# A change to a kernel

A Trainium2 kernel in raw Bass. Each change is traced through the code before it is run; then its result is given, and at the end why.

## The inputs

From the reference program:

~~~python
D_MODEL = 1024
BATCH = 1
SEQ = 1024
DEPTH = 2
GRID_W = 64
CTX_LEN = 256
EPS = 1e-6
Q_BLOCK = 128
ROPE_THETA = 10000.0
F32 = jnp.float32
POOL_WINDOWS = (2, 4, 8, 16)
POOL_GROUP = D_MODEL // 8
POOL_WIDTH = POOL_GROUP * len(POOL_WINDOWS)
DIFF_HEADS = 4
DIFF_HEAD_DIM = 64
DIFF_V_DIM = 2 * DIFF_HEAD_DIM
DIFF_QK_WIDTH = DIFF_HEADS * 2 * DIFF_HEAD_DIM
DIFF_WIDTH = DIFF_HEADS * DIFF_V_DIM
AB_IN_WIDTH = POOL_WIDTH + 2 * DIFF_QK_WIDTH + DIFF_WIDTH
AB_OUT_WIDTH = POOL_WIDTH + DIFF_WIDTH
MLA_HEADS = 16
MLA_NOPE = 64
MLA_ROPE = 32
MLA_QK = MLA_NOPE + MLA_ROPE
MLA_V = 64
MLA_Q_RANK = 384
MLA_KV_RANK = 256
FFN_HIDDEN = -(-(8 * D_MODEL) // (3 * 256)) * 256
N_AB = (DEPTH + 1) // 2
N_MLA = DEPTH // 2
kernel_name = "hybrid_pool_diffattn_mla_prefix_dit"
~~~

The reference program's inputs, by name, type and shape:

~~~text
x: float32 [1, 1024, 1024]
c: float32 [1, 1024]
ctx: float32 [1, 256, 1024]
c_ctx: float32 [1024]
mod_w: float32 [2, 1024, 6144]
mod_b: float32 [2, 6144]
norm_mix_g: float32 [2, 1024]
norm_ffn_g: float32 [2, 1024]
ffn_w_gate: float32 [2, 1024, 2816]
ffn_w_up: float32 [2, 1024, 2816]
ffn_w_down: float32 [2, 2816, 1024]
ab_w_in: float32 [1, 1024, 2048]
ab_w_out: float32 [1, 1024, 1024]
pool_w: float32 [1, 4, 128, 128]
pool_scale: float32 [1, 512]
diff_q_norm_g: float32 [1, 64]
diff_k_norm_g: float32 [1, 64]
diff_lam_q1: float32 [1, 64]
diff_lam_k1: float32 [1, 64]
diff_lam_q2: float32 [1, 64]
diff_lam_k2: float32 [1, 64]
diff_subln_g: float32 [1, 128]
mla_w_dq: float32 [1, 1024, 384]
mla_q_lat_g: float32 [1, 384]
mla_w_uq: float32 [1, 384, 1536]
mla_w_dkv: float32 [1, 1024, 288]
mla_kv_lat_g: float32 [1, 256]
mla_w_ukv: float32 [1, 256, 2048]
mla_q_norm_g: float32 [1, 96]
mla_k_norm_g: float32 [1, 96]
mla_w_out: float32 [1, 1024, 1024]
~~~

## The kernel

This version passes the check below. Parts that the changes do not touch are left out, as marked.

~~~python
from contextlib import ExitStack
import numpy as np
import concourse.bass as bass
from concourse import mybir
F32 = mybir.dt.float32
F32R = mybir.dt.float32r
ALU = mybir.AluOpType
ACT = mybir.ActivationFunctionType
AX = mybir.AxisListType
D = 1024
KT = D // 128
LAT, CTX = 1024, 256
T = LAT + CTX
DEPTH = 2
# ... lines 15 to 18 left out
HEADS1, NOPE, ROPE, VD1 = 16, 64, 32, 64
QK1 = NOPE + ROPE
Q_RANK, KV_RANK = 384, 256
# ... lines 22 to 26 left out
BANK = 512
CHUNKS = ((0, 512), (512, 512), (1024, 256))
RANGES = ((0, LAT, 0), (LAT, T, 1))
TT = T // 128
QT = LAT // 128
# ... lines 32 to 41 left out
class Piece:
    def __init__(self, stream, slots, iters):
        self.slots, self.iters, self.n0, self.uses0 = slots, iters, stream.n, list(stream.uses)
        stream.n += len(slots) * iters
        for s in slots:
            stream.uses[s] += iters
    def number(self, i, j):
        return i * len(self.slots) + (self.n0 + j)
    def filled(self, i, j):
        s = self.slots[j]
        return i * (16 * self.slots.count(s)) + 16 * (self.uses0[s] + self.slots[:j].count(s) + 1)
# ... lines 53 to 55 left out
RING = 3
class Env:
    def __init__(self, nc, dram):
        self.nc, self.dram = nc, dram
        self.live, self.clearing = [], []
    def sbuf(self, ctx):
        return lambda name, shape, dt: ctx.enter_context(self.nc.sbuf_tensor(name, shape, dt))
# ... lines 63 to 66 left out
        def sem(name):
            self.live.append(self.nc.alloc_semaphore(name=name))
            return self.live[-1]
# ... lines 70 to 73 left out
def each(eng, n):
    return eng.Fori(0, n)
def load_block(e, sp, p, i, j, src):
    sp.wait_ge(e.split_done, p.number(i, j) + 1)
    s = p.slots[j]
    sp.dma_start(e.raw[:, s, 0:src.shape[1]], src).then_inc(e.raw_full[s], 16)
def settle_pool(e):
    e.nc.gpsimd.tensor_tensor(e.spare[:, 0:1], e.ident[:, 0:1], e.ident[:, 0:1], ALU.mult)
def settle_pe(e, col):
    e.nc.tensor.matmul(e.ps[:, col:col + 1], e.ident[:], e.ident[:, 0:1], start=True, stop=True)
def split_block(e, pool, p, i, j, n):
    nc, s, num = e.nc, p.slots[j], p.number(i, j)
    pool.wait_ge(e.raw_full[s], p.filled(i, j))
    pool.wait_ge(e.w_used, num + 1)
    settle_pool(e)
    nc.gpsimd.tensor_scalar(e.whi[:, s, 0:n], e.raw[:, s, 0:n], 1.0, None, ALU.mult).then_inc(e.split_hi, 1)
    pool.wait_ge(e.split_hi, num + 1)
    nc.gpsimd.tensor_tensor(e.wlo[:, s, 0:n], e.raw[:, s, 0:n], e.whi[:, s, 0:n].bitcast(F32),
                            ALU.subtract).then_inc(e.split_done, 1)
def block_ready(e, pe, p, i, j):
    pe.wait_ge(e.split_done, p.number(i, j) + 1 + RING)
def block_used(e, eng, p, i, j):
    eng.wait_ge(e.w_used, p.number(i, j) + 1 + RING)
def free_at_start(eng, counts):
    for s, n in counts:
        eng.sem_inc(s, n)
# ... lines 100 to 107 left out
def weight_pairs(e, s, m, acts, kt=KT):
    w = lambda buf, k: buf[:, s, k * m:(k + 1) * m]
    return [(w(e.whi, k), w(e.wlo, k), *acts(k)) for k in range(kt)]
def modulation(e, mod_w):
    nc = e.nc
    with ExitStack() as ctx:
        sb, sem = e.phase(ctx)
# ... lines 115 to 123 left out
        iters = DEPTH * 12 // 3
# ... lines 125 to 218 left out
def norm(e, name, src, groups, width, gain, shift, hi, lo, ranges, load=None):
    nc = e.nc
    n_tok = ranges[-1][1]
    tt = n_tok // 128
    G = len(groups)
    order = [(g, k) for g, ks in enumerate(groups) for k in ks]
    nt = len(order)
    with ExitStack() as ctx:
        sb, sem = e.phase(ctx)
        sq = sb(f"{name}_sq", [128, 2, n_tok], F32)
        acc = sb(f"{name}_acc", [128, 2, n_tok], F32)
        rms = sb(f"{name}_rms", [128, G * tt], F32)
        rstd = sb(f"{name}_rstd", [128, G * tt], F32)
        tmp = sb(f"{name}_tmp", [128, 2, n_tok], F32)
        s = {x: sem(f"{name}_{x}") for x in ("in", "sq", "acc", "sum", "rms", "rstd", "bc", "tmp", "hi", "lo")}
        with nc.Block() as block:
# ... lines 235 to 240 left out
            def _(act):
# ... lines 242 to 248 left out
                nc.scalar.activation(rms[:], e.ps[:, 7 * BANK:7 * BANK + G * tt], ACT.Sqrt,
                                     bias=e.eps[:, 0:1], scale=1.0 / width).then_inc(s["rms"], 1)
# ... lines 251 to 319 left out
def project0(e, stream, ahi, alo):
    nc = e.nc
    S = e.scratch
    p = Piece(stream, [0, 1, 2, 3], HEADS0)
    with ExitStack() as ctx:
        sb, sem = e.phase(ctx)
        e.rings(ctx)
        cos, sin = sb("cos0", [128, LAT], F32), sb("sin0", [128, LAT], F32)
        sq = sb("p0_sq", [128, T], F32)
        xg = sb("p0_xg", [128, 2, T], F32)
        xs = sb("p0_xs", [128, 2, LAT], F32)
        rot = sb("p0_rot", [128, 2, T], F32)
        qh = sb("p0_hi", [128, 1, T], F32R)
        ql = sb("p0_lo", [128, 1, T], F32R)
        vt = sb("p0_vt", [128, T], F32)
        vs = sb("p0_vs", [128, TT, 2, VD0], F32R)
        rms = sb("p0_rms", [128, 2 * TT], F32)
        rstd = sb("p0_rstd", [128, 2 * TT], F32)
# ... lines 338 to 341 left out
        ST, TR = 6 * BANK, 7 * BANK
        with nc.Block() as block:
# ... lines 344 to 355 left out
            def _(pool):
                def rotate(i, j):
                    pool.wait_ge(s["out"], i * 12 + 3 * j + 3 + 3)
                    pool.wait_ge(s["lo"], i * 2 + j + 1)
                    nc.gpsimd.tensor_tensor(rot[:, j, 0:LAT], xg[:, j, 0:LAT], cos[:], ALU.mult).then_inc(s["mul"], 1)
                    nc.gpsimd.tensor_scalar(rot[:, j, LAT:T], xg[:, j, LAT:T], 1.0, None, ALU.mult).then_inc(s["mul"], 1)
                    pool.wait_ge(s[f"xs{j}"], i * 64 + 64)
                    nc.gpsimd.tensor_tensor(xs[:, j, :], xs[:, j, :], sin[:], ALU.mult).then_inc(s["mul"], 1)
                    pool.wait_ge(s["mul"], i * 6 + 3 * j + 3)
                    nc.gpsimd.tensor_tensor(rot[:, j, 0:LAT], rot[:, j, 0:LAT], xs[:, j, :], ALU.add).then_inc(s["rot"], 1)
# ... lines 366 to 373 left out
            def _(act):
# ... lines 375 to 390 left out
                def root(i, j):
                    act.wait_ge(s["sum"], i * 2 + j + 2)
                    act.wait_ge(s["rstd"], i * 2 + j + 1)
                    nc.scalar.activation(rms[:], e.ps[:, ST:ST + 2 * TT], ACT.Sqrt, bias=e.eps[:, 0:1],
                                         scale=1.0 / HD0).then_inc(s["rms"], 1)
# ... lines 396 to 399 left out
                def high(i, j):
                    act.wait_ge(s["nrm"], i * 2 + j + 2)
                    act.wait_ge(s["st"], i * 128 + 64 * j + 1)
                    nc.scalar.activation(qh[:, 0, :], rot[:, j, :], ACT.Copy).then_inc(s["hi"], 1)
                def store(i, j):
                    act.wait_ge(s["lo"], i * 2 + j + 3)
                    dst = S["q0"] if j == 0 else S["k0"]
                    for m in range(2):
                        for x, buf in enumerate((qh, ql)):
                            act.dma_start(dst[bass.ds(i * 4 + (2 * m + x), 1), :, :].rearrange("o p t -> p (o t)"),
                                          buf[64 * m:64 * m + 64, 0, :].bitcast(F32)).then_inc(s["st"], 16)
# ... lines 411 to 437 left out
            def _(pe):
# ... lines 439 to 445 left out
                def sums(i, j):
                    pe.wait_ge(s["out"], i * 12 + 3 * j + 3 + 3)
                    pe.wait_ge(s["rms"], i * 2 + j + 1)
                    for t in range(TT):
                        last = nc.tensor.matmul(e.ps[:, ST + 2 * t:ST + 2 * t + 2], sq[:, t * 128:(t + 1) * 128],
                                                e.sel[:, 0:2], start=True, stop=True)
                    last.then_inc(s["sum"], 1)
                def spread(i, j):
                    pe.wait_ge(s["rstd"], i * 2 + j + 2)
                    pe.wait_ge(s["nrm"], i * 2 + j + 1)
                    for t in range(TT):
                        last = nc.tensor.transpose(
                            e.ps[:, 3 * BANK + t * 128:3 * BANK + (t + 1) * 128],
                            wide[:, t * 128:(t + 1) * 128],
                            e.ident[:])
                    last.then_inc(s["bc"], 1)
# ... lines 462 to 478 left out
            def _(dve):
                def recip(i, j):
                    dve.wait_ge(s["rms"], i * 2 + j + 2)
                    nc.vector.reciprocal(rstd[:], rms[:]).then_inc(s["rec"], 1)
                    dve.wait_ge(s["rec"], i * 2 + j + 1)
                    dve.wait_ge(s["bc"], i * 2 + j + 1)
                    nc.vector.tensor_copy(wide[:].rearrange("p (m d) -> p m d", d=HD0),
                                          rstd[:].rearrange("p (m o) -> p m o", o=1).broadcast_to([128, 2 * TT, HD0]))\
                      .then_inc(s["rstd"], 1)
                def normed(i, j):
                    dve.wait_ge(s["bc"], i * 2 + j + 2)
                    dve.wait_ge(s["rot"], i * 2 + j + 3)
                    nc.vector.tensor_tensor(rot[:, j, :], rot[:, j, :], e.ps[:, 3 * BANK:3 * BANK + T],
                                            ALU.mult).then_inc(s["nrm"], 1)
                def low(i, j):
                    dve.wait_ge(s["hi"], i * 2 + j + 1)
                    nc.vector.tensor_tensor(ql[:, 0, :], rot[:, j, :], qh[:, 0, :].bitcast(F32),
                                            ALU.subtract).then_inc(s["lo"], 1)
# ... lines 497 to 519 left out
def attention0(e, ot):
    nc, S = e.nc, e.scratch
    NQ, NK = 10, 22
    with ExitStack() as ctx:
        sb, sem = e.phase(ctx)
        qs = sb("a0_q", [128, 2, 2, T], F32R)
        ks = sb("a0_k", [128, 2, 2, 2, T], F32R)
        vs = sb("a0_v", [128, 2, TT, 2, VD0], F32R)
# ... lines 528 to 542 left out
        def unit(k):
            u, kk = KEYS0[k % NK]
            first = {0: 0, 1: 4, 2: 8}[u]
            return u, kk, list(range(first, first + (4 if u < 2 else 2)))
        with nc.Block() as block:
# ... lines 548 to 566 left out
            def walk(step):
                for h in range(HEADS0):
                    for n, (q, keys) in enumerate(SLOTS0):
                        step(h, q, [NK * h + k for k in keys if NK * h + k >= 0])
                for q, keys in TAIL0:
                    step(HEADS0 - 1, None, [NK * (HEADS0 - 1) + k for k in keys])
            @block.tensor
            def _(pe):
# ... lines 575 to 588 left out
                def turn(k):
# ... lines 590 to 618 left out
                def step(h, q, keys):
                    first = [] if q is None else [score(h, q, m, c) for m in range(2) for c in range(3) if q < 8 or c == 2]
# ... lines 621 to 653 left out
            def _(act):
                def step(h, q, keys):
# ... lines 656 to 669 left out
                    for m in range(2):
# ... lines 671 to 673 left out
                        dst = probs(q, a, b) if m == 0 else p1[:, at % 2, a:b]
                        x = (2 * at + m) % 4
                        nc.scalar.activation(dst, e.ps[:, m * 3 * BANK + a:m * 3 * BANK + b], ACT.Exp,
                                             bias=nb[:, x:x + 1], accum_out=rs[:, x:x + 1]).then_inc(s["exp"], 1)
# ... lines 678 to 703 left out
def pool_mixer(e, ahi, alo):
    nc, S = e.nc, e.scratch
    segs = ((PAD, 0, LAT), (3 * PAD + LAT, LAT, CTX))
    W = LAT + CTX + 4 * PAD
    G = len(WINDOWS)
    with ExitStack() as ctx:
        sb, sem = e.phase(ctx)
# ... lines 711 to 716 left out
        with nc.Block() as block:
# ... lines 718 to 729 left out
            def low(dve, g):
                for c, (a, w) in enumerate(CHUNKS):
                    dve.wait_ge(s["hi"], 3 * g + c + 1)
                    x = VEC["pool_scale"][0] + g
                    nc.vector.scalar_tensor_tensor(alo[:, g, a:a + w], e.ps[:, (g % 2) * 3 * BANK + a:(g % 2) * 3 * BANK + a + w],
                                                   e.vec[:, x:x + 1], ahi[:, g, a:a + w].bitcast(F32),
                                                   ALU.mult, ALU.subtract).then_inc(s["lo"], 1)
            @block.vector
            def _(dve):
                dve.wait_ge(s["in"], 16 * (2 + 2 * G))
                sums = 0
                for g, w in enumerate(WINDOWS):
                    src, m = u[:, g, :], 1
# ... lines 743 to 745 left out
                    while m < w:
                        dst = (wa, wb)[m.bit_length() % 2]
# ... lines 748 to 753 left out
                        src, m = dst, 2 * m
# ... lines 755 to 761 left out
                    dve.wait_ge(s["sum"], sums)
# ... lines 763 to 779 left out
            def _(act):
                for g in range(G):
                    x = VEC["pool_scale"][0] + g
                    for c, (a, w) in enumerate(CHUNKS):
                        act.wait_ge(s["y"], 3 * g + c + 1)
                        nc.scalar.activation(ahi[:, g, a:a + w], e.ps[:, (g % 2) * 3 * BANK + a:(g % 2) * 3 * BANK + a + w],
                                             ACT.Copy, scale=e.vec[:, x:x + 1]).then_inc(s["hi"], 1)
def mix_out(e, name, stream, h, acts, n_tok, w_dram, layer, load_h=None):
# ... lines 788 to 791 left out
    with ExitStack() as ctx:
        sb, sem = e.phase(ctx)
        e.rings(ctx)
        s = {x: sem(f"{name}_{x}") for x in ("h", "chunk", "out")}
        with nc.Block() as block:
# ... lines 797 to 811 left out
            def _(pe):
                with each(pe, p.iters) as i:
                    for j in range(4):
                        block_ready(e, pe, p, i, j)
                        for c, (a, w) in enumerate(chunks):
                            pe.wait_ge(s["out"], i * 4 * n + j * n + c + 1)
                            last = products(nc, e.ps[:, a:a + w], weight_pairs(e, j, 128, lambda k: acts(k, a, w)))
                            last.then_inc(s["chunk"] if c < n - 1 else e.w_used, 1)
            @block.vector
            def _(dve):
                if load_h:
                    dve.wait_ge(s["h"], 16 * KT)
                with each(dve, p.iters) as i:
                    for j in range(4):
                        for c, (a, w) in enumerate(chunks):
                            if c < n - 1:
                                dve.wait_ge(s["chunk"], i * 4 * (n - 1) + j * (n - 1) + c + 1)
# ... lines 829 to 837 left out
def ffn(e, name, stream, h, ahi, alo, n_tok, w_dram, layer):
# ... lines 839 to 842 left out
    first = Piece(stream, [0, 1, 2, 0], 1)
    mid = Piece(stream, [1, 2, 0, 1, 2, 0], pairs - 1)
    end = Piece(stream, [1, 2], 1)
    with ExitStack() as ctx:
        sb, sem = e.phase(ctx)
# ... lines 848 to 852 left out
        s = {x: sem(f"{name}_{x}") for x in ("gate", "silu", "up", "prod", "hi", "lo", "down", "out")}
        NB = KT * n
        with nc.Block() as block:
            @block.sync
            def _(sp):
                e.clear_old(sp)
                free_at_start(sp, [(s["silu"], n), (s["prod"], n), (s["out"], 2), (s["down"], 1)])
                def load(p, i, j, at):
                    load_block(e, sp, p, i, j, w_dram[bass.ds(at, 1), :, :].rearrange("o p f -> p (o f)"))
# ... lines 862 to 911 left out
            def done(eng, p, i, j, at, c, which):
                if c < n - 1:
                    eng.wait_ge(s[which], at * (n - 1) + c + 1)
# ... lines 915 to 917 left out
            def _(act):
                def tile(p, i, jg, at, t):
# ... lines 920 to 923 left out
                    for c, (a, w) in enumerate(chunks):
# ... lines 925 to 927 left out
                        nc.scalar.activation(hh[:, t, a:a + w], hm[:, a:a + w], ACT.Copy).then_inc(s["hi"], 1)
# ... lines 929 to 965 left out
def latents1(e, stream, ahi, alo, cq, ck, kx, ksq, cos, sin):
    nc = e.nc
    p = Piece(stream, [0, 1, 2, 0, 1, 2], 1)
    R = slice(NOPE, QK1)
    with ExitStack() as ctx:
        sb, sem = e.phase(ctx)
        e.rings(ctx, 3)
        xs = sb("l1_swapped", [128, LAT], F32)
        s = {x: sem("l1_" + x) for x in ("tab", "chunk", "out", "xs", "mul")}
        jobs = [(j, c) for j in range(6) for c in range(2 if j < 3 else 3)]
        with nc.Block() as block:
            @block.sync
            def _(sp):
                e.clear_old(sp)
                sp.dma_start(cos[R, :], e.dram["cos1"]).then_inc(s["tab"], 16)
                sp.dma_start(sin[R, :], e.dram["sin1"]).then_inc(s["tab"], 16)
                for j in range(6):
                    load_block(e, sp, p, 0, j, e.dram["w_down1"][j, :, :])
                sp.wait_ge(s["out"], len(jobs))
                for a, b in ((64, 80), (80, 64)):
                    sp.dma_start(xs[a:a + 16, :], kx[b:b + 16, 0:LAT]).then_inc(s["xs"], 16)
            @block.gpsimd
            def _(pool):
                for j in range(6):
                    split_block(e, pool, p, 0, j, 1024)
                pool.wait_ge(s["tab"], 32)
                pool.wait_ge(s["xs"], 32)
                nc.gpsimd.tensor_tensor(kx[R, 0:LAT], kx[R, 0:LAT], cos[R, :], ALU.mult).then_inc(s["mul"], 1)
                nc.gpsimd.tensor_tensor(xs[R, :], xs[R, :], sin[R, :], ALU.mult).then_inc(s["mul"], 1)
                pool.wait_ge(s["mul"], 2)
                nc.gpsimd.tensor_tensor(kx[R, 0:LAT], kx[R, 0:LAT], xs[R, :], ALU.add).then_inc(s["mul"], 1)
                pool.wait_ge(s["mul"], 3)
            @block.tensor
            def _(pe):
                for n, (j, c) in enumerate(jobs):
                    a, w = CHUNKS[c]
                    if c == 0:
                        block_ready(e, pe, p, 0, j)
                    if n >= 6:
                        pe.wait_ge(s["out"], n - 5)
                    last = products(nc, e.ps[:, (n % 6) * BANK:(n % 6) * BANK + w],
                                    weight_pairs(e, p.slots[j], 128, lambda k: (ahi[:, k, a:a + w], alo[:, k, a:a + w])))
                    last.then_inc(s["chunk"] if c < (1 if j < 3 else 2) else e.w_used, 1)
            @block.scalar
            def _(act):
                chunks = 0
                a0, _b0 = VEC["k_g1"]
                for n, (j, c) in enumerate(jobs):
                    a, w = CHUNKS[c]
                    if c < (1 if j < 3 else 2):
                        chunks += 1
                        act.wait_ge(s["chunk"], chunks)
                    else:
                        block_used(e, act, p, 0, j)
                    o = e.ps[:, (n % 6) * BANK:(n % 6) * BANK + w]
                    if j < 3:
                        ins = nc.scalar.activation(cq[:, j, a:a + w], o, ACT.Copy)
                    elif j < 5:
                        ins = nc.scalar.activation(ck[:, j - 3, a:a + w], o, ACT.Copy)
                    else:
                        nc.scalar.activation(ksq[R, a:a + w], o[R, :], ACT.Square)
# ... lines 1027 to 1051 stand in the diff
        with nc.Block() as block:
# ... lines 1053 to 1185 stand in the diff
                    act.wait_ge(s["turn"], h * 2 + c + 3)
                    nc.scalar.activation(vs[:, t0:t0 + n, 0, :], e.ps[:, TR:TR + n * 64].rearrange("p (t v) -> p t v", v=64),
                                         ACT.Copy).then_inc(s["vhi"], 1)
                def store(h, j):
                    act.wait_ge(s["lo"], h * 2 + j + 3)
                    st, dst, bufs = ((s["stq"], S["q1"], (qh, ql)), (s["stk"], S["k1"], (kh, kl)))[j]
# ... lines 1192 to 1201 stand in the diff
            @block.vector
# ... lines 1203 to 1221 stand in the diff
                    t0, n = VCH[c]
# ... lines 1223 to 1241 stand in the diff
        sb, sem = e.phase(ctx)
        qs = sb("a1_q", [128, 2, 2, LAT], F32R)
        ks = sb("a1_k", [128, 2, 2, T], F32R)
        vs = sb("a1_v", [128, 2, TT, 3 * VD1], F32R)
        p = sb("a1_p", [128, 2, LAT], F32)
        ph, pl = sb("a1_ph", [128, 2, LAT], F32R), sb("a1_pl", [128, 2, LAT], F32R)
        raw, rec, whole = sb("a1_raw", [128, LAT], F32), sb("a1_recip", [64, LAT], F32), sb("a1_whole", [128, LAT], F32)
        top, neg = sb("a1_top", [128, QT, 3], F32), sb("a1_negmax", [128, QT], F32R)
        ident = sb("a1_ident", [128, 128], F32R)
        s = {x: sem("a1_" + x) for x in ("qk0", "qk1", "v0", "v1", "rows", "aux", "auxr", "neg", "st", "exp", "pl",
                                         "pv", "raw", "rec", "whole", "ohi", "out")}
        OB, XB = 4 * BANK, 6 * BANK
        KS, MAXES = TT, 20
        AUX = MAXES + 2
        UNITS = {1: range(0, 3), 2: range(3, 6), 3: range(6, 9), 4: range(9, 12), 5: range(12, 15), 6: range(15, 18),
                 7: range(18, 20), 8: range(20, 22)}
        def unit(u):
            return (u // 2, u % 2) if u < 16 else (2 * (u - 16), 2)
        def walk(eng, step):
            def head(h, par, tiles, more=True):
                for kk in range(KS):
                    step(h, par, tiles, kk, more)
            head(0, 0, (0, None))
            with each(eng, HEADS1 // 2 - 1) as i:
                head(i * 2 + 1, 1, (i, i))
                head(i * 2 + 2, 0, (i + 1, i))
            head(HEADS1 - 1, 1, (HEADS1 // 2 - 1,) * 2, False)
        with nc.Block() as block:
            @block.sync
            def _(sp):
                e.clear_old(sp)
                free_at_start(sp, [(s["auxr"], 2), (s["exp"], 8), (s["pv"], 2), (s["raw"], 1),
                                   (s["whole"], 1), (s["ohi"], 1), (s["out"], 1), (s["neg"], 1)])
                def load(h, par, first):
                    if not first:
                        sp.wait_ge(s["st"], h * 2 * KS - 2 * KS)
                    for x in range(2):
                        sp.dma_start(qs[0:QK1, par, x, :].bitcast(F32), S["q1"][bass.ds(h * 2 + x, 1), :, :]
                                     .rearrange("o p t -> p (o t)")).then_inc(s[f"qk{par}"], 16)
                        sp.dma_start(ks[0:QK1, par, x, :].bitcast(F32), S["k1"][bass.ds(h * 2 + x, 1), :, :]
                                     .rearrange("o p t -> p (o t)")).then_inc(s[f"qk{par}"], 16)
                    if not first:
                        sp.wait_ge(s["pv"], h * KS - KS + 2)
                    sp.dma_start(vs[:, par, :, :].rearrange("p t v -> p (t v)").bitcast(F32),
                                 S["v1"][bass.ds(h, 1), :, :].rearrange("o p f -> p (o f)")).then_inc(s[f"v{par}"], 16)
                load(0, 0, True)
# ... lines 1288 to 1357 left out
            def _(dve):
                def read_aux(g, par, u):
                    bank = XB + (u % 2) * BANK
                    dve.wait_ge(s["aux"], g * AUX + u + 1)
                    if u >= MAXES:
                        x = u - MAXES
                        nc.vector.tensor_copy(qs[QK1:QK1 + 1, par, 0, x * BANK:(x + 1) * BANK],
                                              e.ps[QK1:QK1 + 1, bank:bank + BANK]).then_inc(s["auxr"], 1)
# ... lines 1366 to 1387 left out
                def recip(g, x):
                    if x == 0:
                        dve.wait_ge(s["raw"], g + 2)
                        dve.wait_ge(s["whole"], g + 1)
                    nc.vector.reciprocal(rec[:, x * 128:(x + 1) * 128], raw[64:128, x * 128:(x + 1) * 128]).then_inc(s["rec"], 1)
                def divide(g, par):
                    dve.wait_ge(s["rec"], g * QT + QT)
# ... lines 1395 to 1397 left out
                def low(g, par, tile):
                    dve.wait_ge(s["ohi"], g + 2)
                    nc.vector.tensor_tensor(place(ol, par, tile), whole[64 * par:64 * par + 64, :],
                                            place(oh, par, tile).bitcast(F32), ALU.subtract).then_inc(s["out"], 1)
                zeros = p[:].rearrange("p x t -> p (x t)")[QK1:QK1 + 1, :]
                nc.vector.memset(zeros, 0.0).then_inc(s["rows"], 1)
                nc.vector.tensor_copy(ident[:], e.ident[:]).then_inc(s["rows"], 1)
                dve.wait_ge(s["rows"], 2)
                for par in range(2):
                    nc.vector.tensor_scalar(ks[QK1:QK1 + 1, par, 0, :], zeros[:, 0:T], 1.0, None, ALU.add).then_inc(s["rows"], 1)
                    nc.vector.tensor_copy(ks[QK1:QK1 + 1, par, 1, :], zeros[:, 0:T]).then_inc(s["rows"], 1)
                    nc.vector.tensor_copy(qs[QK1:QK1 + 1, par, 1, :], zeros[:, 0:LAT]).then_inc(s["rows"], 1)
# ... lines 1410 to 1416 left out
                dve.wait_ge(s["out"], HEADS1 + 1)
            @block.scalar
            def _(act):
# ... lines 1420 to 1433 left out
                def copy_out(g):
                    act.wait_ge(s["pv"], g * KS + KS + 2)
                    act.wait_ge(s["whole"], g + 1)
                    nc.scalar.activation(raw[:, :], e.ps[:, OB:OB + LAT], ACT.Copy).then_inc(s["raw"], 1)
                def high(g, par, tile):
                    act.wait_ge(s["whole"], g + 2)
                    nc.scalar.activation(place(oh, par, tile), whole[64 * par:64 * par + 64, :], ACT.Copy).then_inc(s["ohi"], 1)
# ... lines 1441 to 1453 left out
def program(nc, dram, out):
    e = Env(nc, dram)
    stream = Stream()
    top = ExitStack()
    with top:
        sb = e.sbuf(top)
        def sem(name):
            return top.enter_context(nc.semaphore(name))
        e.scratch = {n: nc.dram_tensor("scratch_" + n, shape, dt, kind="Internal").ap() for n, shape, dt in (
# ... lines 1463 to 1466 left out
        e.ps = top.enter_context(nc.psum_tensor("ps", [128, 8 * BANK], F32))
        e.vec, e.ident, e.sel = sb("vec", [128, NVEC], F32), sb("ident", [128, 128], F32), sb("sel", [128, 130], F32)
        e.eps, e.neg_lam, e.subln = sb("eps", [128, 1], F32), sb("neg_lam", [128, 1], F32), sb("subln", [128, 1], F32)
# ... lines 1470 to 1473 left out
        e.consts, stored = sem("consts"), sem("stored")
        e.raw_full = [sem(f"raw_full{i}") for i in range(4)]
        e.split_hi, e.split_done, e.w_used = sem("split_hi"), sem("split_done"), sem("w_used")
        def rings(ctx, slots=4, width=1024, split=True):
# ... lines 1478 to 1486 left out
        with nc.Block() as block:
            @block.gpsimd
            def _(pool):
                pool.sem_inc(e.split_done, RING)
            @block.tensor
            def _(pe):
                pe.sem_inc(e.w_used, RING)
        def acts(c, name, n_tok=T, tiles=KT):
            return (e.sbuf(c)(name + "_hi", [128, tiles, n_tok], F32R), e.sbuf(c)(name + "_lo", [128, tiles, n_tok], F32R))
        def adaln(name, h, hi, lo, which, layer, part, n_tok=T, load=None):
            ranges = RANGES if n_tok == T else RANGES[:1]
            norm(e, name, lambda k: h[:, k, 0:n_tok], [list(range(KT))], D,
                 lambda k, c: e.gain[:, which, k, c:c + 1],
                 lambda k, c: e.mod[:, layer * 48 + part * 8 + k, c:c + 1],
                 lambda k: hi[:, k, :], lambda k: lo[:, k, :], ranges, load)
        with ExitStack() as c:
            hi, lo = acts(c, "mix0")
            with ExitStack() as c2:
                x = e.sbuf(c2)("x0", [128, KT, T], F32)
                adaln("norm_mix0", x, hi, lo, 0, 0, 0, load=lambda k: dram["x"][k, :, :])
            project0(e, stream, hi, lo)
        h = sb("residual", [128, KT, T], F32)
        with ExitStack() as c:
# ... lines 1510 to 1515 left out
            def load_x(sp, loaded):
                for k in range(KT):
                    sp.dma_start(h[:, k, :], dram["x"][k, :, :]).then_inc(loaded, 16)
            mix_out(e, "out0", stream, h, lambda k, a, w: (hi[:, k, a:a + w], lo[:, k, a:a + w]), T, dram["w_out0"], 0,
                    load_x)
        with ExitStack() as c:
            hi, lo = acts(c, "ffn0_in")
            adaln("norm_ffn0", h, hi, lo, 1, 0, 3)
            ffn(e, "ffn0", stream, h, hi, lo, T, dram["w_ffn"][0], 0)
        with ExitStack() as c:
            new = e.sbuf(c)
            kx, ksq = new("kx", [128, T], F32), new("ksq", [128, T], F32)
            cos, sin = new("cos1", [128, LAT], F32), new("sin1", [128, LAT], F32)
            cq, ck = new("cq", [128, Q_RANK // 128, LAT], F32), new("ck", [128, KV_RANK // 128, T], F32)
            with ExitStack() as c2:
                hi, lo = acts(c2, "mix1")
                adaln("norm_mix1", h, hi, lo, 2, 1, 0)
                latents1(e, stream, hi, lo, cq, ck, kx, ksq, cos, sin)
            cqh, cql = acts(c, "cq", LAT, Q_RANK // 128)
            ckh, ckl = acts(c, "ck", T, KV_RANK // 128)
            qg, kg = VEC["qlat_g"][0], VEC["kvlat_g"][0]
            norm(e, "norm_q", lambda k: cq[:, k, :], [[0, 1, 2]], Q_RANK, lambda k, c_: e.vec[:, qg + k:qg + k + 1], None,
# ... lines 1538 to 1544 stand in the diff
            mix_out(e, "out1", stream, h, lambda k, a, w: (oh[:, k, a:a + w], ol[:, k, a:a + w]), LAT, dram["w_out1"], 1)
        with ExitStack() as c:
            hi, lo = acts(c, "ffn1_in", LAT)
            adaln("norm_ffn1", h, hi, lo, 3, 1, 3, LAT)
            ffn(e, "ffn1", stream, h, hi, lo, LAT, dram["w_ffn"][1], 1)
        with nc.Block() as block:
            @block.sync
            def _(sp):
                for k in range(KT):
                    sp.dma_start(out[k, :, :], h[:, k, 0:LAT]).then_inc(stored, 16)
                sp.wait_ge(stored, 16 * KT)
def _rope(rot_dim):
    n = rot_dim // 4
    freqs = (10000.0 ** (-np.arange(n, dtype=np.float32) / n)).astype(np.float32)
    t = np.arange(LAT)
    row, col = (t // GRID_W).astype(np.float32), (t % GRID_W).astype(np.float32)
    ang = np.concatenate([freqs[:, None] * row, freqs[:, None] * col], axis=0)
    cos, sin = np.cos(ang), np.sin(ang)
    return np.concatenate([cos, cos]).astype(np.float32), np.concatenate([-sin, sin]).astype(np.float32)
def _edges():
    out = np.ones((len(WINDOWS), 2 * PAD), np.float32)
# ... lines 1566 to 1627 left out
def kernel(**inputs):
# ... lines 1629 to 1632 left out
    dram = {k: nc.dram_tensor("in_" + k, v.shape, mybir.dt.from_np(v.dtype), kind="ExternalInput").ap()
# ... lines 1634 to 1638 left out
~~~

## The check

Each version is built for the chip and then run in the instruction-level simulator with its race detector on. The run must end, and the outputs must be finite and agree with the reference within bounds. A version can fail by a data race, a semaphore race, a deadlock, NaN or inf, wrong values, a read of memory that it has not written, or a refusal by the build. The simulator fills memory that was never written with NaN and refuses most reads of bytes that still belong to an earlier tile.

## Change 1, to the kernel above

~~~diff
--- before.py
+++ after.py
@@ -1027,25 +1027,28 @@
                         ins = nc.scalar.activation(kx[R, a:a + w], o[R, :], ACT.Copy, scale=e.vec[R, a0:a0 + 1])
                     ins.then_inc(s["out"], 1)
                 act.wait_ge(s["out"], len(jobs))
-def heads1(e, stream, cqh, cql, ckh, ckl, kx, ksq, cos, sin):
+def heads1(e, stream, cqh, cql, ckh, ckl, kx, ksq, cos, sin, cq, ck):
     nc, S = e.nc, e.scratch
-    p = Piece(stream, [0, 1, 2, 3], HEADS1 // 2)
+    first = Piece(stream, [0, 1], 1)
+    mid = Piece(stream, [2, 3, 0, 1], HEADS1 // 2 - 1)
+    end = Piece(stream, [2, 3], 1)
     KQ, KK = Q_RANK // 128, KV_RANK // 128
     R = slice(NOPE, QK1)
     QT = LAT // 128
     with ExitStack() as ctx:
         sb, sem = e.phase(ctx)
         e.rings(ctx, 4, KQ * 128)
-        qsq = sb("h1_qsq", [128, LAT], F32)
-        xg = sb("h1_xg", [128, LAT], F32)
-        xs = sb("h1_xs", [128, LAT], F32)
+        qsqs = sb("h1_qsq", [128, LAT], F32), cq[:, 0, :]
+        xgs = sb("h1_xg", [128, LAT], F32), cq[:, 1, :]
+        xss = sb("h1_xs", [128, LAT], F32), cq[:, 2, :]
+        vts = sb("h1_vt0", [64, T], F32), sb("h1_vt1", [64, T], F32)
+        kxs, ksqs = (kx, ck[:, 0, :]), (ksq, ck[:, 1, :])
         kn = sb("h1_kn", [128, T], F32)
-        vt = sb("h1_vt", [64, T], F32)
         vs = sb("h1_vs", [128, TT, 3, VD1], F32R)
         qh, ql = sb("h1_qh", [128, LAT], F32R), sb("h1_ql", [128, LAT], F32R)
         kh, kl = sb("h1_kh", [128, T], F32R), sb("h1_kl", [128, T], F32R)
-        rms, rstd = sb("h1_rms", [128, TT], F32), sb("h1_rstd", [128, TT], F32)
-        s = {x: sem("h1_" + x) for x in ("chunk", "out", "sum", "xs", "mul", "rot", "rms", "rstd", "bc", "nrm", "hi", "lo",
+        rms, rstd = sb("h1_rms", [128, 2, 16], F32), sb("h1_rstd", [128, 2, 16], F32)
+        s = {x: sem("h1_" + x) for x in ("chunk", "out", "sum", "xs0", "xs1", "mul", "rot", "rms", "rstd", "bc", "nrm", "hi", "lo",
                                          "turn", "vhi", "vlo", "stq", "stk", "stv", "ones")}
         ST, TR, RB = 6 * BANK, 7 * BANK, 3 * BANK
         VCH = ((0, 8), (8, 2))
@@ -1053,133 +1056,150 @@
             @block.sync
             def _(sp):
                 e.clear_old(sp)
-                free_at_start(sp, [(s["out"], 3), (s["sum"], 2), (s["rot"], 1), (s["rms"], 1), (s["rstd"], 1), (s["bc"], 1),
+                free_at_start(sp, [(s["out"], 3), (s["sum"], 2), (s["rot"], 1), (s["rms"], 2), (s["rstd"], 2), (s["bc"], 2),
                                    (s["nrm"], 1), (s["lo"], 2), (s["turn"], 2), (s["vlo"], 1), (s["stq"], 1), (s["stk"], 1),
                                    (s["stv"], 1)])
-                with each(sp, p.iters) as i:
-                    for j in range(4):
-                        src = (e.dram["w_uq"], e.dram["w_ukv"])[j % 2]
-                        load_block(e, sp, p, i, j, src[bass.ds(i * 2 + j // 2, 1), :, :].rearrange("o p f -> p (o f)"))
+                def load(p, i, j, h):
+                    for x in range(2):
+                        src = (e.dram["w_uq"], e.dram["w_ukv"])[x]
+                        load_block(e, sp, p, i, j + x, src[bass.ds(h, 1), :, :].rearrange("o p f -> p (o f)"))
+                load(first, 0, 0, 0)
+                with each(sp, mid.iters) as i:
+                    load(mid, i, 0, i * 2 + 1)
+                    load(mid, i, 2, i * 2 + 2)
+                load(end, 0, 0, HEADS1 - 1)
+            def parity(p, j):
+                return 0 if p is end or j == 0 else 1
+            def walk(eng, head):
+                head(first, 0, 0, 0, None)
+                with each(eng, mid.iters) as i:
+                    head(mid, i, 0, i * 2 + 1, i * 2)
+                    head(mid, i, 2, i * 2 + 2, i * 2 + 1)
+                head(end, 0, 0, HEADS1 - 1, HEADS1 - 2)
             @block.gpsimd
             def _(pool):
-                def rotate(i, x):
-                    h = i * 2 + x
-                    pool.wait_ge(e.split_done, p.number(i, 2 * x + 1) + 1 + RING)
-                    pool.wait_ge(s["xs"], h * 32 + 32)
+                def rotate(h, x, p, i, j):
+                    xg, xs = xgs[x], xss[x]
+                    pool.wait_ge(e.split_done, p.number(i, j + 1) + 1 + RING)
+                    pool.wait_ge(s[f"xs{x}"], (h - x) * 16 + 32)
                     nc.gpsimd.tensor_tensor(xg[R, :], xg[R, :], cos[R, :], ALU.mult).then_inc(s["mul"], 1)
                     pool.wait_ge(s["mul"], h * 2 + 1)
                     nc.gpsimd.tensor_tensor(xs[R, :], xs[R, :], sin[R, :], ALU.mult).then_inc(s["mul"], 1)
                     pool.wait_ge(s["mul"], h * 2 + 2)
                     nc.gpsimd.tensor_tensor(xg[R, :], xg[R, :], xs[R, :], ALU.add).then_inc(s["rot"], 1)
                     pool.wait_ge(s["rot"], h + 2)
-                with each(pool, p.iters) as i:
-                    split_block(e, pool, p, i, 0, KQ * 128)
-                    split_block(e, pool, p, i, 1, KK * 128)
-                    rotate(i, 0)
-                    split_block(e, pool, p, i, 2, KQ * 128)
-                    split_block(e, pool, p, i, 3, KK * 128)
-                    rotate(i, 1)
+                def head(p, i, j, m, h):
+                    split_block(e, pool, p, i, j, KQ * 128)
+                    split_block(e, pool, p, i, j + 1, KK * 128)
+                    if h is not None:
+                        rotate(h, parity(p, j), p, i, j)
+                walk(pool, head)
+                rotate(HEADS1 - 1, 1, end, 0, 0)
             @block.tensor
             def _(pe):
-                def head(i, x):
-                    h = i * 2 + x
-                    block_ready(e, pe, p, i, 2 * x)
+                def project_q(p, i, j, m):
+                    block_ready(e, pe, p, i, j)
                     for c in range(2):
                         a, w = CHUNKS[c]
-                        pe.wait_ge(s["out"], h * 5 + c + 1)
+                        pe.wait_ge(s["out"], m * 5 + c + 1)
                         last = products(nc, e.ps[:, a:a + w],
-                                        weight_pairs(e, 2 * x, 128, lambda k: (cqh[:, k, a:a + w], cql[:, k, a:a + w]), KQ))
+                                        weight_pairs(e, p.slots[j], 128, lambda k: (cqh[:, k, a:a + w], cql[:, k, a:a + w]), KQ))
                         last.then_inc(s["chunk"] if c < 1 else e.w_used, 1)
-                    block_ready(e, pe, p, i, 2 * x + 1)
+                def project_kv(p, i, j, m):
+                    block_ready(e, pe, p, i, j)
                     for c, (a, w) in enumerate(CHUNKS):
-                        pe.wait_ge(s["out"], h * 5 + 3 + (c + 1 if c < 2 else 0))
+                        pe.wait_ge(s["out"], m * 5 + 3 + (c + 1 if c < 2 else 0))
                         last = products(nc, e.ps[:, a:a + w],
-                                        weight_pairs(e, 2 * x + 1, 128, lambda k: (ckh[:, k, a:a + w], ckl[:, k, a:a + w]), KK))
+                                        weight_pairs(e, p.slots[j], 128, lambda k: (ckh[:, k, a:a + w], ckl[:, k, a:a + w]), KK))
                         last.then_inc(s["chunk"] if c < 2 else e.w_used, 1)
-                    sums(h, 0)
-                    for c, (t0, n) in enumerate(VCH):
-                        pe.wait_ge(s["out"], h * 5 + 5 + 3)
-                        pe.wait_ge(s["vlo"], h * 2 + c + 1)
-                        settle_pe(e, TR)
-                        for t in range(n):
-                            last = nc.tensor.transpose(e.ps[:, TR + t * 64:TR + (t + 1) * 64],
-                                                       vt[:, (t0 + t) * 128:(t0 + t + 1) * 128], e.ident[0:64, 0:64])
-                        last.then_inc(s["turn"], 1)
-                        if c == 0:
-                            spread(h, 0)
-                            sums(h, 1)
-                    spread(h, 1)
-                def sums(h, j):
-                    src, tt = ((qsq, QT), (ksq, TT))[j]
+                def sums(h, x, j):
+                    src, tt = ((qsqs[x], QT), (ksqs[x], TT))[j]
                     pe.wait_ge(s["out"], h * 5 + (2, 5)[j] + 3)
                     pe.wait_ge(s["rms"], h * 2 + j + 1)
                     for t in range(tt):
-                        last = nc.tensor.matmul(e.ps[:, ST + t:ST + t + 1], src[0:QK1, t * 128:(t + 1) * 128],
+                        last = nc.tensor.matmul(e.ps[:, ST + j * 16 + t:ST + j * 16 + t + 1], src[0:QK1, t * 128:(t + 1) * 128],
                                                 e.sel[0:QK1, 2:3], start=True, stop=True)
                     last.then_inc(s["sum"], 1)
+                def turn(h, x, c):
+                    t0, n = VCH[c]
+                    pe.wait_ge(s["out"], h * 5 + 5 + 3)
+                    pe.wait_ge(s["vlo"], h * 2 + c + 1)
+                    settle_pe(e, TR)
+                    for t in range(n):
+                        last = nc.tensor.transpose(e.ps[:, TR + t * 64:TR + (t + 1) * 64],
+                                                   vts[x][:, (t0 + t) * 128:(t0 + t + 1) * 128], e.ident[0:64, 0:64])
+                    last.then_inc(s["turn"], 1)
                 def spread(h, j):
-                    pe.wait_ge(s["rstd"], h * 2 + j + 2)
+                    pe.wait_ge(s["rstd"], h * 2 + j + 3)
                     pe.wait_ge(s["nrm"], h * 2 + j + 1)
                     for t in range((QT, TT)[j]):
                         last = nc.tensor.transpose(e.ps[:, RB + t * 128:RB + (t + 1) * 128],
-                                                   rstd[:, t:t + 1].broadcast_to([128, 128]), e.ident[:])
+                                                   rstd[:, j, t:t + 1].broadcast_to([128, 128]), e.ident[:])
                     last.then_inc(s["bc"], 1)
-                with each(pe, p.iters) as i:
-                    head(i, 0)
-                    head(i, 1)
+                def start(h, x):
+                    sums(h, x, 0)
+                    sums(h, x, 1)
+                    turn(h, x, 0)
+                def finish(h, x):
+                    spread(h, 0)
+                    turn(h, x, 1)
+                    spread(h, 1)
+                def head(p, i, j, m, h):
+                    x = parity(p, j)
+                    project_q(p, i, j, m)
+                    if h is not None:
+                        start(h, x)
+                    project_kv(p, i, j + 1, m)
+                    if h is not None:
+                        finish(h, x)
+                walk(pe, head)
+                start(HEADS1 - 1, 1)
+                finish(HEADS1 - 1, 1)
             @block.scalar
             def _(act):
                 kg = VEC["k_g1"][0]
-                def head(i, x):
-                    h = i * 2 + x
-                    act.wait_ge(s["sum"], h * 2 + 1)
-                    act.wait_ge(s["lo"], h * 2 + 1)
+                def copy_q(p, i, j, m, x):
+                    if m is not None:
+                        act.wait_ge(s["sum"], m * 2 - 1)
+                        act.wait_ge(s["lo"], m * 2 - 1)
                     for c in range(2):
                         a, w = CHUNKS[c]
                         if c < 1:
-                            act.wait_ge(s["chunk"], h * 3 + 1)
+                            act.wait_ge(s["chunk"], (0 if m is None else m) * 3 + 1)
                         else:
-                            block_used(e, act, p, i, 2 * x)
-                        nc.scalar.activation(qsq[0:QK1, a:a + w], e.ps[0:QK1, a:a + w], ACT.Square)
-                        nc.scalar.activation(xg[0:QK1, a:a + w], e.ps[0:QK1, a:a + w], ACT.Copy,
+                            block_used(e, act, p, i, j)
+                        nc.scalar.activation(qsqs[x][0:QK1, a:a + w], e.ps[0:QK1, a:a + w], ACT.Square)
+                        nc.scalar.activation(xgs[x][0:QK1, a:a + w], e.ps[0:QK1, a:a + w], ACT.Copy,
                                              scale=e.qg1[0:QK1, :]).then_inc(s["out"], 1)
-                    act.wait_ge(s["out"], h * 5 + 2 + 3)
+                    act.wait_ge(s["out"], (0 if m is None else m) * 5 + 2 + 3)
+                    if m is not None:
+                        act.wait_ge(s["rot"], m)
                     for a, b in ((64, 80), (80, 64)):
-                        act.dma_start(xs[a:a + 16, :], xg[b:b + 16, :]).then_inc(s["xs"], 16)
-                    act.wait_ge(s["sum"], h * 2 + 2)
-                    act.wait_ge(s["nrm"], h * 2 + 1)
-                    act.wait_ge(s["turn"], h * 2 + 2)
+                        act.dma_start(xss[x][a:a + 16, :], xgs[x][b:b + 16, :]).then_inc(s[f"xs{x}"], 16)
+                def copy_kv(p, i, j, m, x):
+                    if m is not None:
+                        act.wait_ge(s["sum"], m * 2)
+                        act.wait_ge(s["nrm"], m * 2 - 1)
+                        act.wait_ge(s["turn"], m * 2)
                     for c, (a, w) in enumerate(CHUNKS):
                         if c < 2:
-                            act.wait_ge(s["chunk"], h * 3 + 2 + c)
+                            act.wait_ge(s["chunk"], (0 if m is None else m) * 3 + 2 + c)
                         else:
-                            block_used(e, act, p, i, 2 * x + 1)
-                        nc.scalar.activation(ksq[0:NOPE, a:a + w], e.ps[0:NOPE, a:a + w], ACT.Square)
-                        nc.scalar.activation(kx[0:NOPE, a:a + w], e.ps[0:NOPE, a:a + w], ACT.Copy,
+                            block_used(e, act, p, i, j)
+                        nc.scalar.activation(ksqs[x][0:NOPE, a:a + w], e.ps[0:NOPE, a:a + w], ACT.Square)
+                        nc.scalar.activation(kxs[x][0:NOPE, a:a + w], e.ps[0:NOPE, a:a + w], ACT.Copy,
                                              scale=e.vec[0:NOPE, kg:kg + 1])
-                        nc.scalar.activation(vt[:, a:a + w], e.ps[64:128, a:a + w], ACT.Copy).then_inc(s["out"], 1)
-                    root(h, 0)
-                    act.wait_ge(s["stv"], h * 16 + 1)
-                    vhigh(h, 0)
-                    root(h, 1)
-                    high(h, 0)
-                    vhigh(h, 1)
-                    store(h, 0)
-                    high(h, 1)
-                    act.wait_ge(s["vlo"], h * 2 + 2 + 1)
-                    act.dma_start(S["v1"][bass.ds(h, 1), :, :].rearrange("o p f -> p (o f)"),
-                                  vs[:].rearrange("p t x v -> p (t x v)").bitcast(F32)).then_inc(s["stv"], 16)
-                    store(h, 1)
+                        nc.scalar.activation(vts[x][:, a:a + w], e.ps[64:128, a:a + w], ACT.Copy).then_inc(s["out"], 1)
                 def root(h, j):
                     tt = (QT, TT)[j]
                     act.wait_ge(s["sum"], h * 2 + j + 3)
                     act.wait_ge(s["rstd"], h * 2 + j + 1)
-                    nc.scalar.activation(rms[:, 0:tt], e.ps[:, ST:ST + tt], ACT.Sqrt, bias=e.eps[:, 0:1],
+                    nc.scalar.activation(rms[:, j, 0:tt], e.ps[:, ST + j * 16:ST + j * 16 + tt], ACT.Sqrt, bias=e.eps[:, 0:1],
                                          scale=1.0 / QK1).then_inc(s["rms"], 1)
-                def high(h, j):
+                def high(h, x, j):
                     act.wait_ge(s["nrm"], h * 2 + j + 2)
                     act.wait_ge(s["stq" if j == 0 else "stk"], h * 32 + 1)
-                    dst, src = ((qh, xg), (kh, kn))[j]
+                    dst, src = ((qh, xgs[x]), (kh, kn))[j]
                     nc.scalar.activation(dst[0:QK1, :], src[0:QK1, :], ACT.Copy).then_inc(s["hi"], 1)
                 def vhigh(h, c):
                     t0, n = VCH[c]
@@ -1192,10 +1212,32 @@
                     for x, buf in enumerate(bufs):
                         act.dma_start(dst[bass.ds(h * 2 + x, 1), :, :].rearrange("o p t -> p (o t)"),
                                       buf[0:QK1, :].bitcast(F32)).then_inc(st, 16)
-                act.wait_ge(s["ones"], TT)
-                with each(act, p.iters) as i:
-                    head(i, 0)
-                    head(i, 1)
+                def start(h, x):
+                    root(h, 0)
+                    root(h, 1)
+                    act.wait_ge(s["stv"], h * 16 + 1)
+                    vhigh(h, 0)
+                def finish(h, x):
+                    high(h, x, 0)
+                    vhigh(h, 1)
+                    high(h, x, 1)
+                    store(h, 0)
+                    act.wait_ge(s["vlo"], h * 2 + 2 + 1)
+                    act.dma_start(S["v1"][bass.ds(h, 1), :, :].rearrange("o p f -> p (o f)"),
+                                  vs[:].rearrange("p t x v -> p (t x v)").bitcast(F32)).then_inc(s["stv"], 16)
+                    store(h, 1)
+                def head(p, i, j, m, h):
+                    x = parity(p, j) if h is not None else 1
+                    copy_q(p, i, j, None if h is None else m, 1 - x)
+                    if h is not None:
+                        start(h, x)
+                    copy_kv(p, i, j + 1, None if h is None else m, 1 - x)
+                    if h is not None:
+                        finish(h, x)
+                act.wait_ge(s["ones"], TT + 2)
+                walk(act, head)
+                start(HEADS1 - 1, 1)
+                finish(HEADS1 - 1, 1)
                 act.wait_ge(s["stq"], HEADS1 * 32 + 1)
                 act.wait_ge(s["stk"], HEADS1 * 32 + 1)
                 act.wait_ge(s["stv"], HEADS1 * 16 + 1)
@@ -1203,19 +1245,21 @@
             def _(dve):
                 def recip(h, j):
                     tt = (QT, TT)[j]
-                    dve.wait_ge(s["rms"], h * 2 + j + 2)
+                    dve.wait_ge(s["rms"], h * 2 + j + 3)
                     dve.wait_ge(s["bc"], h * 2 + j + 1)
-                    nc.vector.reciprocal(rstd[:, 0:tt], rms[:, 0:tt]).then_inc(s["rstd"], 1)
-                def normed(h, j):
-                    dve.wait_ge(s["bc"], h * 2 + j + 2)
+                    nc.vector.reciprocal(rstd[:, j, 0:tt], rms[:, j, 0:tt]).then_inc(s["rstd"], 1)
+                def normed(h, x, j):
+                    dve.wait_ge(s["bc"], h * 2 + j + 3)
                     if j == 0:
                         dve.wait_ge(s["rot"], h + 2)
-                    dst, src, n = ((xg, xg, LAT), (kn, kx, T))[j]
+                    else:
+                        dve.wait_ge(s["lo"], h * 2 + 2)
+                    dst, src, n = ((xgs[x], xgs[x], LAT), (kn, kxs[x], T))[j]
                     nc.vector.tensor_tensor(dst[0:QK1, :], src[0:QK1, :], e.ps[0:QK1, RB:RB + n],
                                             ALU.mult).then_inc(s["nrm"], 1)
-                def low(h, j):
+                def low(h, x, j):
                     dve.wait_ge(s["hi"], h * 2 + j + 1)
-                    dst, src, hi = ((ql, xg, qh), (kl, kn, kh))[j]
+                    dst, src, hi = ((ql, xgs[x], qh), (kl, kn, kh))[j]
                     nc.vector.tensor_tensor(dst[0:QK1, :], src[0:QK1, :], hi[0:QK1, :].bitcast(F32),
                                             ALU.subtract).then_inc(s["lo"], 1)
                 def vlow(h, c):
@@ -1223,19 +1267,22 @@
                     dve.wait_ge(s["vhi"], h * 2 + c + 1)
                     nc.vector.tensor_tensor(vs[:, t0:t0 + n, 2, :], e.ps[:, TR:TR + n * 64].rearrange("p (t v) -> p t v", v=64),
                                             vs[:, t0:t0 + n, 0, :].bitcast(F32), ALU.subtract).then_inc(s["vlo"], 1)
+                def finish(h, x):
+                    recip(h, 0)
+                    recip(h, 1)
+                    vlow(h, 0)
+                    normed(h, x, 0)
+                    normed(h, x, 1)
+                    low(h, x, 0)
+                    vlow(h, 1)
+                    low(h, x, 1)
                 for t in range(TT):
                     nc.vector.tensor_copy(vs[:, t, 1, :], e.sel[:, 2:2 + VD1]).then_inc(s["ones"], 1)
-                with each(dve, p.iters) as i:
-                    for x in range(2):
-                        h = i * 2 + x
-                        recip(h, 0)
-                        vlow(h, 0)
-                        normed(h, 0)
-                        recip(h, 1)
-                        low(h, 0)
-                        vlow(h, 1)
-                        normed(h, 1)
-                        low(h, 1)
+                nc.vector.tensor_copy(kxs[1][R, :], kx[R, :]).then_inc(s["ones"], 1)
+                nc.vector.tensor_copy(ksqs[1][R, :], ksq[R, :]).then_inc(s["ones"], 1)
+                with each(dve, HEADS1 // 2) as i:
+                    finish(i * 2, 0)
+                    finish(i * 2 + 1, 1)
 def attention1(e, oh, ol):
     nc, S = e.nc, e.scratch
     with ExitStack() as ctx:
@@ -1538,7 +1585,7 @@
                  lambda k: cqh[:, k, :], lambda k: cql[:, k, :], ((0, LAT, 0),))
             norm(e, "norm_kv", lambda k: ck[:, k, :], [[0, 1]], KV_RANK, lambda k, c_: e.vec[:, kg + k:kg + k + 1], None,
                  lambda k: ckh[:, k, :], lambda k: ckl[:, k, :], ((0, T, 0),))
-            heads1(e, stream, cqh, cql, ckh, ckl, kx, ksq, cos, sin)
+            heads1(e, stream, cqh, cql, ckh, ckl, kx, ksq, cos, sin, cq, ck)
         with ExitStack() as c:
             oh, ol = acts(c, "o1", LAT)
             attention1(e, oh, ol)
~~~

### Trace

1. Hunks in order.
- Allocation: `first`, `mid`, `end` pieces; second buffers alias `cq[:, 0..2, :]` and `ck[:, 0..1, :]`; `vts` doubled; `rms`, `rstd` become [128, 2, 16]; `xs` splits into `xs0`, `xs1`.
- Sync: `rms`, `rstd`, `bc` start at 2; loads follow the pieces.
- `parity`, `walk`: head m is projected while head h = m-1 is finished.
- Pool: `rotate(h)` follows the splits of m.
- PE: `project_q`, `start`, `project_kv`, `finish`; sums at `ST + j*16`.
- ACT: `copy_q`, `start`, `copy_kv`, `finish`; `ones` waits `TT + 2`.
- DVE: new order, new `lo` wait, copies of rows R into `kxs[1]`, `ksqs[1]`.
- Call: passes `cq, ck`.

2. Slots and parity. Head 0 uses slots 0,1; `mid` j=0,1 slots 2,3, j=2,3 slots 0,1; `end` slots 2,3. Blocks: 2 + 28 + 2 = 32, as before. `parity` gives 0 for h = 2i and for h = 14, 1 for h = 2i+1. ACT writes buffer `1 - x` = m % 2, and buffer 0 for m = 0. Consistent.

3. Starting values: out 3, sum 2, rot 1, rms 2, rstd 2, bc 2, nrm 1, lo 2, turn 2, vlo 1. Per head: out +5, sum, rms, rstd, bc, nrm, lo, turn, vlo +2, rot +1. Event (h, j) of `sum` completes at 2h+j+3, of `nrm` at 2h+j+2, of `lo` at 2h+j+3.

4. First writers. `cq` and `ck` were read by `norm_q`, `norm_kv` in earlier blocks. Rows R of `kxs[1]`, `ksqs[1]` come from the two DVE copies; ACT waits `ones` >= 12 before everything, and PE's `sums(1,1,1)` follows ACT's `out`. Rows 0:64 come from `copy_kv`. The copies start at partition 64 on both sides. `xss[1]` rows 64:96 come from the DMAs. Growth is one [64, T] tile, 5 KiB per partition; the total cannot be formed from the printed lines.

5. `xs` counts. `(h - x) * 16 + 32`: h=0 gives 32, h=2 gives 64, h=1 gives 32, h=15 gives 256 = 8 × 32. Each semaphore has one pair in flight: `copy_q(m)` waits `rot` >= m, which is rotate(m-2) complete, before refilling `xss[m % 2]`.

6. Does the first round stall? PE `project_q(0)` needs out 1, 2. ACT copies give out 5. `project_kv(0)` waits 4, 5, 3; ACT brings out to 8. `project_q(1)` waits 6, 7. `sums(0,0,0)` needs out 5, rms 1; `sums(0,0,1)` out 8, rms 2; `turn(0,0,0)` vlo 1. ACT `copy_q(1)` needs sum 1, lo 1; roots need sum 3, 4 and rstd 1, 2. `recip` needs rms 3, 4 and bc 1, 2. `project_kv(1)` waits 9, 10, 8. `spread(0,0)` needs rstd 3, `normed(0,0,0)` needs bc 3 and rot 2. Pool's rotate(0) follows the split of block 3, which needs `w_used` >= 4, block 0 used. `turn(0,0,1)` needs vlo 2 from `vlow(0,0)`, whose vhi came in ACT `start`. `spread(0,1)` needs nrm 2. `vlow(0,1)` needs `vhigh(0,1)`, after `high(0,0,0)`. All reachable.

7. Steady state and end. Split of block 2m+1 needs block 2m-2 used, which PE finishes before `finish(m-2)`; rotate(m-1) is needed only in `finish(m-1)`. No cycle. The tail runs rotate(15), `start(15,1)`, `finish(15,1)` on each engine; DVE runs 16 finishes.

8. PSUM banks 0-2. `project_kv` chunk 2 waits m*5+3, the end of `copy_kv(m-1)`, the last reader of bank 2. `project_q(m)` chunk c waits m*5+c+1, the kv copy of chunk c of m-1. Unchanged arithmetic, and it still matches the counts.

9. Bank 6, now shared by two column ranges: j=0 at 0..7, j=1 at 16..25. PE issues `sums(h,x,0)` then `sums(h,x,1)`. The second waits out >= 5h+8, which `project_q(h+1)` has nearly implied, and rms >= 2h+2, which is `root(h-1,1)` complete. It does not wait for `root(h,0)`, which completes at rms = 2h+3. ACT's `root(h,0)` waits only sum >= 2h+3, met when `sums(h,x,0)` ends. With h=0: sum reaches 3, ACT reads columns 0..7 of bank 6 on all 128 partitions, while PE writes columns 16..25 of bank 6 on all 128 partitions, needing only rms >= 2, the starting value.

10. Was this closed before? The old `rms` started at 1, so `sums(h,1)` waiting 2h+2 meant `root(h,0)` complete. The raised start value removes that order. Does another wait restore it? ACT reaches `root(h,0)` after `copy_q(h+1)`, whose waits are sum >= 2h+1, lo >= 2h+1, `chunk`, `w_used` of the q block, ACT's own `out`, and `rot`; all PE events among these precede `sums(h,x,1)`. PE's waits before `sums(h,x,1)` name ACT events no later than `root(h-1,1)` and `copy_kv(h)`. Neither direction is ordered. The Trainium skill, "PSUM — Partial Sum Buffer", states that a TensorE write and a ScalarE read in one bank and quadrant collide even at disjoint columns, and that guarding goes by bank, not address. The pair is unordered on every head. `start=True` clears bits, not data, so the j=0 values survive.

11. Other side of bank 6. `sums(h+1,·,0)` waits rms >= 2h+3, only `root(h,0)`. `root(h,1)` precedes `copy_kv(h+1)` on ACT, and that sum waits out >= 5(h+1)+5; PE also passed `spread(h,1)` with rstd >= 2h+4, which follows `recip(h,1)` and so `root(h,1)`. Ordered.

12. SBUF reuse. `copy_q(m)` waits sum >= 2m-1 = `sums(m-2,0)` and lo >= 2m-1 = `low(m-2,0)`: frees `qsqs`, `xgs`. `copy_kv(m)` waits sum 2m = `sums(m-2,1)`, nrm 2m-1 = `normed(m-2,1)`, turn 2m = `turn(m-2,1)`. `normed(h,x,1)` waits lo >= 2h+2 = `low(h-1,1)` before rewriting `kn`. `root(h,j)` waits `recip(h-1,j)`; `recip(h,j)` waits `spread(h-1,j)`. These close.

13. Banks 3-5 and 7. `spread(h,j)` waits nrm 2h+j+1, the previous reader. `turn` waits vlo 2h+c+1, and `vlow` follows `vhigh` by `vhi`. `low` writes `ql` after `high`, which waited `stq` >= 32h+1. `vhigh(h,0)` follows the `stv` wait. Guarded.

14. Weighing. Counts, liveness, first writers and SBUF reuse all close. The one open place is steps 9 and 10: ACT's `root(h,0)` read of bank 6 against PE's `sums(h,x,1)` write to other columns of the same bank, first at h=0. The check counts a bank conflict as a data race, so that is the forecast; a pass remains possible if the detector tracks only bytes or real overlap in time, since ACT may still be busy with `copy_q(1)` while both sums finish.

Verdict before the run: it fails with a data race (chance of passing: 30 in 100).

### Result

The version failed with a data race.

~~~text
PsumBankConflict: PSUM bank conflict (core 0): Activation READ(ps) and the earlier PE WRITE(ps) both use PSUM bank 6, partitions 0-31, and nothing orders them: the earlier instruction is PE instruction #8613 and engine Activation is only synchronized with PE instructions through #8603.
Prior Instruction I-8291 :  PE Matmult out=[dt.float32@ps_set+3097:[[4096, 128], [1, 1]]] in=[dt.float32@sel_set+2:[[130, 96], [1, 1]], dt.float32@ksq_set+1152:[[1280, 96], [1, 128]]] start_tensor_calc=True stop_tensor_calc=True tile_size=(128, 128) tile_position=(0, 0)  update:S[h1_sum]++1
Current Instruction I-8731 : ACT Activation wait:S[h1_rstd]>=R[Activation_tmp_8728] out=[dt.float32@h1_rms_set:[[32, 128], [1, 8]]] in=[dt.float32@ps_set+3072:[[4096, 128], [1, 8]], dt.float32@eps_set:[[1, 128], [1, 1]], 0.010416666666666666, 0] func=ActivationFunctionType.Sqrt  update:S[h1_rms]++1
~~~

## Trying a fix

Steps 9 and 10 found this fault. PE #8613, the last j=1 matmul at column 3097 (`ST + 16 + 9`), and the ACT `root` read at 3072 share bank 6. ACT is synchronized through #8603. Moving the `root` wait to both sums' completion orders the pair by bank.

~~~diff
--- before.py
+++ after.py
@@ -1193,5 +1193,5 @@
                 def root(h, j):
                     tt = (QT, TT)[j]
-                    act.wait_ge(s["sum"], h * 2 + j + 3)
+                    act.wait_ge(s["sum"], h * 2 + 4)
                     act.wait_ge(s["rstd"], h * 2 + j + 1)
                     nc.scalar.activation(rms[:, j, 0:tt], e.ps[:, ST + j * 16:ST + j * 16 + tt], ACT.Sqrt, bias=e.eps[:, 0:1],
~~~

`sum` starts at 2, so 2h+4 means `sums(h,x,1)` is complete before either root. That sum needs only `root(h-1,1)` and `copy_kv(h)`, both earlier on ACT, so no cycle forms. The next head's sums follow `root(h,1)` through the `out` wait in `project_q(h+2)`, or at the tail through `rstd`. Banks 0-5 and 7 recount as guarded. What remains is a fault hidden behind the first, perhaps in left-out lines. Chance of passing: 87 in 100.

The patched version passed the check.

The run confirms that the single line clears the bank conflict and that no second fault shows; the patched version was not run on a chip. The patch cures the fault, since both sums now finish before either root reads their bank. It gives up the overlap of `root(h, 0)`, and of the first `recip` behind it, with `sums(h, x, 1)`. The two-head pipeline stays whole.

## Why change 1 failed

The rule is the message's, and the Trainium skill, "PSUM — Partial Sum Buffer", agrees: two engines in one bank and quadrant collide even at disjoint columns. In the passing kernel `rms` started at 1, so the unchanged PE wait before the j=1 sums meant that `root(h, 0)` had completed. On a chip, an overlap in time would raise a collision error and could give the Sqrt wrong data (not run).

The trace in hindsight. Steps 9 and 10 decided it. Step 9's "waits only sum >= 2h+3" leaves out the wait of `root(h,0)` for rstd >= 2h+1, which names `recip(h-1,0)` and does not order the pair. Step 11's first reason is false: out >= 5(h+1)+5 is reached at the end of `copy_q(h+1)`, which ACT runs before `root(h,1)`, so that wait does not order the root; the step's conclusion stands on its second reason, `spread(h,1)` waiting rstd >= 2h+4, and the patched version still relies on such an order between heads. Step 7's "needed only in `finish(m-1)`" overlooks the `rot` wait in `copy_q(m+1)`, which comes after ACT's `finish(m-1)` and adds no cycle. The result settles step 14's doubt: the detector reports the bank conflict at disjoint columns from missing order alone. Step 4's claim that `norm_q` and `norm_kv` finished with `cq` and `ck` rested on the left-out lines of `norm`, its growth figure left out `rms` and `rstd` (40 to 128 bytes per partition each), and its space total was not formed.

To carry over. When a change alters a semaphore's start value, recompute which event each unchanged wait now names. Check also that any two accesses by different engines to one PSUM bank in the same quadrant are ordered, whatever the columns.
